# A change to a kernel

A Trainium2 kernel in raw Bass. Each change is traced through the code before it is run; then its result is given, and at the end why.

## The inputs

From the reference program:

~~~python
D_MODEL = 1024
BATCH = 1
SEQ = 256
DEPTH = 2
GRID_W = 64
CTX_LEN = 256
FOURIER_GROUPS = 4
FOURIER_GROUP_DIM = 128
FOURIER_DIM = FOURIER_GROUPS * FOURIER_GROUP_DIM
MLA_HEADS = 8
MLA_NOPE = 64
MLA_ROPE = 32
MLA_QK = MLA_NOPE + MLA_ROPE
MLA_V = 64
MLA_Q_LORA = 384
MLA_KV_LORA = 256
MLA_SCALE = MLA_QK ** -0.5
ROPE_PAIRS = MLA_ROPE // 4
ROPE_BASE = 10000.0
Q_BLOCK = 128
RWKV_HEADS = 8
RWKV_HEAD = 64
RWKV_DIM = RWKV_HEADS * RWKV_HEAD
DECAY_LORA = 64
AAA_LORA = 64
GATE_LORA = 128
RWKV_IN = 3 * RWKV_DIM + DECAY_LORA + AAA_LORA + GATE_LORA
GN_EPS = 64e-5
N_BRANCHES = 3
IN_SIZES = (FOURIER_DIM, MLA_Q_LORA, MLA_KV_LORA, MLA_ROPE, RWKV_IN, D_MODEL, D_MODEL, D_MODEL)
IN_DIM = FOURIER_DIM + MLA_Q_LORA + MLA_KV_LORA + MLA_ROPE + RWKV_IN + N_BRANCHES * D_MODEL
N_EXPERTS = 16
N_GROUPS = 4
EXPERTS_PER_GROUP = N_EXPERTS // N_GROUPS
GROUP_SCORE_TOPK = 2
TOP_K = 2
EXPERT_FF = 512
SHARED_FF = 512
NORM_EPS = 1e-6
F32 = jnp.float32
~~~

The reference program's inputs, by name, type and shape:

~~~text
x: float32 [1, 256, 1024]
c: float32 [1, 1024]
ctx: float32 [1, 256, 1024]
c_ctx: float32 [1024]
w_ada: float32 [2, 1024, 6144]
b_ada: float32 [2, 6144]
norm1_g: float32 [2, 1024]
norm2_g: float32 [2, 1024]
w_in: float32 [2, 1024, 6048]
q_norm_g: float32 [2, 384]
kv_norm_g: float32 [2, 256]
w_uq: float32 [2, 384, 768]
w_ukv: float32 [2, 256, 1024]
rwkv_mu: float32 [2, 1792]
rwkv_w0: float32 [2, 2, 512]
rwkv_w_up: float32 [2, 2, 64, 512]
rwkv_a0: float32 [2, 2, 512]
rwkv_a_up: float32 [2, 2, 64, 512]
rwkv_g_up: float32 [2, 128, 512]
rwkv_k_k: float32 [2, 512]
rwkv_k_a: float32 [2, 512]
rwkv_r_k: float32 [2, 8, 64]
rwkv_gn_g: float32 [2, 512]
rwkv_gn_b: float32 [2, 512]
w_proj_a: float32 [2, 512, 1024]
w_proj_b: float32 [2, 512, 1024]
w_proj_c: float32 [2, 512, 1024]
w_out: float32 [2, 1024, 1024]
router_w: float32 [1024, 16]
router_b: float32 [16]
exp_w_gate: float32 [2, 16, 1024, 512]
exp_w_up: float32 [2, 16, 1024, 512]
exp_w_down: float32 [2, 16, 512, 1024]
sh_w_gate: float32 [2, 1024, 512]
sh_w_up: float32 [2, 1024, 512]
sh_w_down: float32 [2, 512, 1024]
final_norm_g: float32 [1024]
~~~

## The kernel

This version passes the check below. Parts that the changes do not touch are left out, as marked.

~~~python
from contextlib import ExitStack
import math
import numpy as np
import concourse.bass as bass
from concourse import mybir
F32 = mybir.dt.float32
ALU = mybir.AluOpType
ACT = mybir.ActivationFunctionType
AX_X = mybir.AxisListType.X
P = 128
D = 1024
KD = D // P
DEPTH = 2
SEQ, CTX = 256, 256
T = SEQ + CTX
GRID_W = 64
FG, FGD = 4, 128
HEADS, NOPE, ROPE, VD = 8, 64, 32, 64
# ... lines 19 to 22 left out
RD = RH * RN
RJ = RD // P
RIN = 3 * RD + 64 + 64 + 128
RT = RIN // P
NE, NG, EPG, FF = 16, 4, 4, 512
# ... lines 28 to 31 left out
CH = 64
NCH = SEQ // CH
# ... lines 34 to 36 left out
NTAB = max(TILES)
ZEROS = 256
LEVELS = [2, 4, 8, 16, 32]
# ... lines 40 to 44 left out
VEC = {}
_n = 0
for _name, _w in (("n1", 8), ("n2", 8), ("bada", 48), ("qg", 3), ("kvg", 2), ("mu", RT), ("w0", 8), ("a0", 8),
                  ("kk", 4), ("ka", 4), ("rk", 4), ("gng", 4), ("gnb", 4)):
    VEC[_name] = _n
    _n += _w
NVEC = _n
# ... lines 52 to 59 stand in the diff
NCON = _n
NDFT = 2 * FGD + 4 * SEQ
HW = 3 * QK + 2 * NOPE
NSLOT = 3
N_ADA = 12
EARLY = 4
LATE = 2 * N_ADA - EARLY
L_SECOND = ("F", "Q", "KV", "DFT", "UKV")
L_THIRD = ("R", "K", "V", "WAG", "LORA") + tuple(f"MERGE{n}" for n in range(12)) + ("OUT0", "OUT1", "SG", "SU", "SD")
# ... lines 69 to 71 left out
LOAD = {x: n for n, x in enumerate(LOADS)}
assert all(LOAD[x, l] % NSLOT == n for l in range(DEPTH) for x, n in (("SG", 0), ("SU", 1), ("SD", 2), ("LORA", 0)))
def build(nc, xT, cT, vec, fng, rb, rw, w_ada, w_in, headw, w_ukv, lora, w_a, w_b, w_c, w_out,
# ... lines 75 to 77 left out
    with ExitStack() as ctx:
# ... lines 79 to 81 left out
        def sem(name):
            if name not in sems:
                sems[name] = ctx.enter_context(nc.semaphore(name))
            return sems[name]
        ps = ctx.enter_context(nc.psum_tensor("ps", [P, 8, 512], F32))
        X = sb("X", [P, KD, T])
# ... lines 88 to 100 left out
        total = sb("total", [P, 3, 2, RJ])
# ... lines 102 to 110 left out
        def con_(name, w=CH):
            return cons[:, CON[name]:CON[name] + w]
        ident, ones, hsum = con_("ident", P), con_("ones", P), con_("heads", P)
# ... lines 114 to 119 left out
        TOP = 7168
# ... lines 121 to 130 left out
        R, V, KK = (place(TOP + 2048 * n, 4) for n in range(3))
# ... lines 132 to 143 left out
                if taken[n] + units * 256 <= spare[n].shape[1]:
                    taken[n] += units * 256
                    return spare[n][:, taken[n] - units * 256:taken[n]]
            raise AssertionError("no room")
        def quads(x, n=1):
            x = x.rearrange("p (x j n) -> p x j n", x=n, n=CH)
            return x if n > 1 else x[:, 0]
# ... lines 151 to 157 stand in the diff
                 "Vt": [[quads(raw[d][:, 512 * p:512 * p + 256]) for d in range(2)] for p in range(2)],
                 "E3": [[ER[p][d][:, 0] for d in range(2)] for p in range(2)],
                 "Rq": [[ER[p][d][:, 1] for d in range(2)] for p in range(2)],
                 "Bt": [[quads(BK[p][d][:, 0:256]) for d in range(2)] for p in range(2)],
# ... lines 162 to 174 stand in the diff
        sets = [W2, W]
        MT_ = place(SETS, 4, D)
        YT = MT_
        HS = place(SETS + 4096, 4)
        XG, YG = place(SETS + 6144, 2, D), place(SETS + 8192, 2, D)
        XGT = place(SETS + 10240, KD, P)
        SIL, HID, HIDT = (place(SETS + 11264 + 512 * n, 1) for n in range(3))
# ... lines 182 to 192 left out
        batch_of = {n: m for m, (a, b) in enumerate(batches) for n in range(a, b)}
# ... lines 194 to 211 left out
        def handover(who, eng, ins=None):
# ... lines 213 to 231 left out
        def columns(k, d):
            s, c = k // NCH, k % NCH
            return slice((1 - s) * SEQ + (NCH - 1 - c if d else c) * CH, (1 - s) * SEQ + (NCH - 1 - c if d else c) * CH + CH)
        def streams(l, k):
            return k >= NCH or l < DEPTH - 1
        def readouts(l, k):
            return sum(streams(l_, k_) for l_ in range(DEPTH) for k_ in range(STEPS) if (l_, k_) <= (l, k))
        def states(l, k, d):
            return l * (2 * STEPS + 2) + 2 + max(0, 2 * k - 1 + d)
        def nth(N, d, per=1, n=0):
            return 2 * per * N + per * d + n + 1
        def level(N, n, d):
            return 2 * (len(LEVELS) * N + n) + d + 1
        def inverses(N, n, d):
            return 2 * ((len(LEVELS) + 1) * N + n) + d + 1
        def over_pairs(mask):
            return mask.unsqueeze(1).broadcast_to([P, RJ, mask.shape[1]])
        block = ctx.enter_context(nc.Block())
        @block.sync
        def _(sp):
# ... lines 252 to 255 left out
            def rows(ap, k):
# ... lines 257 to 270 left out
            for l in range(DEPTH):
# ... lines 272 to 310 left out
                if l == 0:
                    sp.wait_ge(sem("constants_set"), 4)
                    for at in range(0, D, ZEROS):
                        sp.dma_start(xg[:, at:at + ZEROS].rearrange("(n p) c -> p n c", p=P),
                                     zeros.unsqueeze(1).broadcast_to([P, NTAB + 1, ZEROS])).then_inc(sem("rows_zeroed"), 16)
# ... lines 316 to 345 left out
                pairs = pair_count(sp, l)
# ... lines 347 to 359 left out
        def _(pe):
            mm = nc.tensor.matmul
# ... lines 362 to 392 left out
            for l in range(DEPTH):
# ... lines 394 to 460 left out
                def rotate(i, b):
                    h = l * HEADS + 2 * i + b
                    pe.wait_ge(sem("heads_copied"), 2 * h + 2)
                    mm(ps[0:QK, 0, 0:SEQ], rot[0:QK, :], Qh[0:QK, b, 0:SEQ], start=True, stop=True)\
                        .then_inc(sem("query_turned"), 1)
                def attend(i, b, ahead):
# ... lines 467 to 471 left out
                    def scores(q):
                        k0, k1 = keys(q)
                        mm(ps[:, 3 + q % 2, k0:k1], Qh[0:QK, b, q * P:q * P + P], Kh[0:QK, b, k0:k1],
                           start=True, stop=True).then_inc(sem("scores_ready"), 1)
                    def values(q):
# ... lines 477 to 480 left out
                        for c in range(first, T // P):
                            ins = mm(ps[b * VD:b * VD + VD, 7, q * P:q * P + P],
# ... lines 483 to 487 left out
                    for q in range(n_q):
# ... lines 489 to 503 left out
                        if q:
                            values(q - 1)
                        if n is not None and n + 1 in (N_ADA, 2 * N_ADA):
                            batch_turned(batch_of[n], 2)
                    values(n_q - 1)
# ... lines 509 to 512 left out
                for o in range(RT):
                    n, j = ("R", "K", "V", "WAG")[o // 4], o % 4
# ... lines 515 to 521 left out
                for j in range(RJ):
                    pe.wait_ge(sem("key_squares"), RJ * l + j + 1)
                    mm(ps[:, j, :], hsum, B[0][:, j, :], start=True, stop=True).then_inc(sem("key_sums"), 1)
                loaded(pe, l, "LORA")
                pe.wait_ge(sem("decay_input"), 2 * (l + 1))
                for u in range(2 * RJ):
                    j, d = u // 2, u % 2
                    for half in range(2):
                        if 2 * u + half >= 4:
                            pe.wait_ge(sem("lora_gates"), 16 * l + 2 * u + half - 3)
                        mm(ps[:, 4 + (2 * u + half) % 4, :], slot(l, "LORA")[:, d * RD + j * P:d * RD + j * P + P], DA[:, half, :],
                           start=True, stop=True).then_inc(sem("lora_up"), 1)
# ... lines 534 to 597 stand in the diff
                        for d in range(2):
# ... lines 599 to 617 stand in the diff
                        correct(k - 1)
                    levels(k)
                correct(STEPS - 1)
                for d in range(2):
                    readout(STEPS - 1, d)
                for d in range(2):
                    update(STEPS - 1, d)
                handover("pe", pe)
                for j in range(RJ):
                    pe.wait_ge(sem("bonus_input"), RJ * l + j + 1)
                    mm(ps[:, 4 * (j % 2), 0:w], hsum, TS[:, 0, 0:w], start=True, stop=True)
                    mm(ps[:, 4 * (j % 2) + 1, 0:w], hsum, Y[:, j, 0:w], start=True, stop=True)
                    mm(ps[:, 4 * (j % 2) + 2, 0:w], slot(l, "LORA")[:, 1024 + j * P:1024 + j * P + P], GX[:, 0, 0:w],
                       start=True, stop=True).then_inc(sem("head_sums"), 1)
                    pe.wait_ge(sem("centred_squares"), RJ * l + j + 1)
                    mm(ps[:, 4 * (j % 2) + 3, 0:w], hsum, TS[:, 1, 0:w], start=True, stop=True).then_inc(sem("head_vars"), 1)
                handover("pe", pe)
                o = 24 * l
                for g in range(2):
                    for b, branch in enumerate((FO, AO, Y)):
# ... lines 638 to 649 left out
                for j in range(KD):
                    if j % 4 == 0:
                        loaded(pe, l, f"OUT{j // 4}")
                    product(j, w, weights(l, f"OUT{j // 4}", 512, j % 4), lambda k: M[:, k, 0:w], KD)\
# ... lines 654 to 658 left out
                for t in range(nt):
                    for k in range(KD):
                        ins = mm(ps[:, 7, t * NE:t * NE + NE], H[:, k, t * P:t * P + P], rws[:, k, :],
# ... lines 662 to 682 left out
                for t in range(nt):
                    for q in range(t + 1):
                        mm(ps[:, 7, t * NE:t * NE + NE], cons[:, CON["before"]:CON["before"] + P] if q == t else ones,
                           rt[2][:, q * NE:q * NE + NE], start=(q == 0), stop=(q == t))
                for t in range(nt):
                    ins = mm(ps[:, 7, 128:128 + NE], ones, rt[2][:, t * NE:t * NE + NE], start=(t == 0), stop=(t == nt - 1))
# ... lines 689 to 705 left out
                pairs = pair_count(pe, l)
# ... lines 707 to 757 left out
        def _(act):
# ... lines 759 to 763 left out
            def norm(w, l=0, n=None):
                nonlocal norms
                for k in range(0, KD, 2):
                    act.activation(H[:, k, 0:w], X[:, k, 0:w], ACT.Square).then_inc(sem("squares0"), 1)
# ... lines 768 to 784 left out
            for l in range(DEPTH):
# ... lines 786 to 789 left out
                for o, out_ in enumerate(dst):
                    act.wait_ge(sem("ina_ready"), 10 * l + o + 1)
                    act.copy(out_, ps[0:out_.shape[0], o % 8, 0:out_.shape[1]]).then_inc(sem("ina_copied"), 1)
                handover("act", act, act.copy(dummy[:, 1:2], epst[:, 0:1]))
                base = sum(four[:l])
                for u, (g, q) in enumerate((g, q) for g in range(FG) for q in range(four[l] // FG)):
                    act.wait_ge(sem("fourier_ready"), base + u + 1)
                    act.copy(FO[:, g, q * SEQ:q * SEQ + SEQ], ps[:, 2 + u % 2, 0:SEQ]).then_inc(sem("fourier_out"), 1)
# ... lines 798 to 811 left out
                def copy_head(i, b):
                    act.wait_ge(sem(f"heads_made{b}"), l * (HEADS // 2) + i + 1)
                    act.copy(Qh[0:QK, b, 0:w], ps[0:QK, 0, 0:w]).then_inc(sem("heads_copied"), 1)
                    act.copy(Kh[0:NOPE, b, :], ps[0:NOPE, 1, :]).then_inc(sem("heads_copied"), 1)
                def attend(i, b, ahead):
# ... lines 817 to 826 left out
                    for q in range(n_q):
# ... lines 828 to 832 left out
                        if n is not None and n + 1 in (N_ADA, 2 * N_ADA):
                            act.wait_ge(sem("ada_cols"), batch_of[n])
                            act.wait_ge(sem("ada_rows"), n + 1)
                            act.copy(ROW[:, 0, :], ps[:, 2, :]).then_inc(sem("ada_copied"), 1)
                        k0 = 0 if q < SEQ // P else SEQ
                        act.wait_ge(sem("probs_turned"), qbase + q + 1)
                        act.copy(PT[:, q % 2, k0:T], ps[:, 5 + q % 2, k0:T]).then_inc(sem("probs_copied"), 1)
                copy_head(0, 0)
                head_rounds(attend)
                handover("act", act, act.copy(dummy[:, 1:2], epst[:, 0:1]))
                for o in range(RT):
# ... lines 844 to 848 left out
                    act.copy(PP[:, o % 2, 0:n, 1:SEQ + 1], ps[:, o % 8, 0:n * SEQ].rearrange("p (s n) -> p s n", s=n))\
                       .then_inc(sem("rin_copied"), 1)
                handover("act", act, act.copy(dummy[:, 1:2], epst[:, 0:1]))
                for j in range(RJ):
                    act.wait_ge(sem("key_sums"), RJ * l + j + 1)
                    rsqrt(B[1][:, j, :], ps[:, j, :], 1, 1).then_inc(sem("key_rstd"), 1)
                act.copy(DA[64:128, 1, :], WA[64:128, 0, :])
                act.activation(DA[0:64, 0, :], WA[0:64, 0, :], ACT.Tanh).then_inc(sem("decay_input"), 1)
                act.activation(GX[:, 0, 0:w], GX[:, 0, 0:w], ACT.Sigmoid)
                for u in range(2 * RJ):
                    j, d = u // 2, u % 2
                    for half, (out_, v) in enumerate(((LW[d][:, j, :], "w0"), (TS[:, u % 2, :], "a0"))):
                        act.wait_ge(sem("lora_up"), 16 * l + 2 * u + half + 1)
                        if half and u >= 2:
                            act.wait_ge(sem("rates_used"), 8 * l + u - 1)
                        col = VEC[v] + d * RJ + j
                        act.activation(out_, ps[:, 4 + (2 * u + half) % 4, :], ACT.Sigmoid, bias=vecs[:, l, col:col + 1])\
                           .then_inc(sem("lora_gates"), 1)
                act.preload_act_table_set("natural_log_exp_and_others")
                handover("act", act, act.copy(dummy[:, 1:2], epst[:, 0:1]))
                flat = lambda x: x.rearrange("p j n -> p (j n)")
                part = lambda d, n, x: ps[:, 4 * d + n, 256 * x:256 * x + 256]
                def log_decays(k):
                    for d in range(2):
                        if k >= 2:
                            act.wait_ge(sem("rhs"), nth(l * STEPS + k - 2, d))
                        act.copy(TWICE["E3"][k % 2][d], LW[d][:, :, columns(k, d)]).then_inc(sem("decays"), 1)
                def decays(k, d):
                    act.wait_ge(sem("cumulated"), nth(l * STEPS + k, d))
                    act.activation(flat(TWICE["Rq"][k % 2][d]), flat(ONCE["L"][d]), ACT.Exp, scale=-DECAY)\
                       .then_inc(sem("exps"), 1)
                def decays_before(k, d):
                    act.wait_ge(sem("before"), nth(l * STEPS + k, d))
                    x = flat(TWICE["E3"][k % 2][d])
                    act.activation(x, x, ACT.Exp, scale=-DECAY).then_inc(sem("exps"), 1)
                def growths(k, d):
                    x = flat(ONCE["L"][d])
                    act.wait_ge(sem("exps"), nth(l * STEPS + k, d, 3, 1))
                    act.activation(x, x, ACT.Exp, scale=DECAY).then_inc(sem("exps"), 1)
# ... lines 888 to 895 stand in the diff
                    for d in range(2):
                        act.wait_ge(sem("rhs"), nth(N, d))
                        act.activation(flat(ONCE["RHS"][d]), part(d, 3, 0), ACT.Copy, scale=-1.0).then_inc(sem("rhs_copied"), 1)
                    for d in range(2):
                        act.wait_ge(sem("u"), nth(N, d))
                        act.copy(flat(ONCE["U"][d]), part(d, 3, 1)).then_inc(sem("u_copied"), 1)
                log_decays(0)
# ... lines 903 to 906 left out
                for k in range(STEPS):
                    N = l * STEPS + k
                    more = k + 1 < STEPS
                    turns(k)
                    if k:
                        correct(k - 1)
                    for n in range(len(LEVELS)):
# ... lines 914 to 919 stand in the diff
                            decays(k + 1, 0)
                        if more and n == 3:
                            decays_before(k + 1, 0)
                            growths(k + 1, 0)
                            decays(k + 1, 1)
                            decays_before(k + 1, 1)
                            growths(k + 1, 1)
                correct(STEPS - 1)
                handover("act", act, act.copy(dummy[:, 1:2], epst[:, 0:1]))
                for j in range(RJ):
                    act.wait_ge(sem("head_vars"), RJ * l + j + 1)
                    rsqrt(B[0][:, j, 0:w], ps[:, 4 * (j % 2) + 3, 0:w], RN, 2).then_inc(sem("head_rstd"), 1)
                handover("act", act, act.copy(dummy[:, 1:2], epst[:, 0:1]))
# ... lines 933 to 939 left out
                handover("act", act, act.copy(dummy[:, 1:2], epst[:, 0:1]))
                handover("act", act, act.copy(dummy[:, 1:2], epst[:, 0:1]))
# ... lines 942 to 945 left out
                for t in range(nt):
                    at = sum(nqt[:l]) + t
                    act.wait_ge(sem("tokens_turned"), at + 1)
                    for half in range(2):
                        act.copy(MT_[:, t, 512 * half:512 * half + 512], ps[:, 2 * (t % 2) + half, :])\
# ... lines 951 to 959 left out
                def copy_rows(b, count):
                    act.wait_ge(sem(f"rows_turned{b}"), count)
                    act.copy(XGT[:, 0:4, 0:tr], ps[:, 0, :].rearrange("p (k n) -> p k n", n=P)[:, :, 0:tr])\
# ... lines 963 to 966 left out
                pairs = pair_count(act, l)
# ... lines 968 to 972 left out
                with act.Fori(0, pairs) as i:
                    it = pairs_before + i
                    for b in range(2):
# ... lines 976 to 981 left out
                        act.copy(HIDT[:, 0, 0:groups * P], ps[:, 4, 0:groups * P]).then_inc(sem("hidden_copied"), 1)
                        act.wait_ge(sem("tile_half"), jt + 1)
                        act.wait_ge(sem("result_free"), jt + 1)
                        act.copy(YG[:, b, 0:(groups - 1) * 256], ps[:, 5, 0:(groups - 1) * 256]).then_inc(sem("result_copied"), 1)
                act.preload_act_table_set("natural_log_exp_and_others")
                pairs_before = pairs_before + pairs
                for b in range(2):
                    wait_apart(act, f"rows_loaded{b}", 16 * (pairs_before + (l + 1) * (2 - b)))
                handover("act", act, act.copy(dummy[:, 1:2], epst[:, 0:1]))
            norm(SEQ)
        @block.vector
        def _(dve):
# ... lines 994 to 998 left out
            def odd_squares(w):
                for k in range(1, KD, 2):
                    tt(H[:, k, 0:w], X[:, k, 0:w], X[:, k, 0:w], ALU.mult).then_inc(sem("squares1"), 1)
            def norm(w, l, n, between=None):
# ... lines 1003 to 1006 left out
                for k in range(KD):
                    tt(H[:, k, 0:w], X[:, k, 0:w], RS[:, 0, 0:w], ALU.mult).then_inc(sem("normed"), 1)
# ... lines 1009 to 1013 left out
            for l in range(DEPTH):
# ... lines 1015 to 1080 left out
                def attend(i, b, ahead):
# ... lines 1082 to 1104 left out
                    half = slice(b * VD, b * VD + VD)
                    dve.tensor_copy(AO[half, i, 0:w], ps[half, 7, 0:w])\
# ... lines 1107 to 1113 left out
                for o in range(RT):
                    dst = [R, K1, V][o // 4][:, o % 4, :] if o < 12 else (WA, GX)[o - 12][:, 0, :]
# ... lines 1116 to 1127 left out
                for j in range(RJ):
                    link(ts(KK[:, j, :], K1[:, j, :], vec_("kk", j), None, ALU.mult))
                    tt(B[0][:, j, :], KK[:, j, :], KK[:, j, :], ALU.mult).then_inc(sem("key_squares"), 1)
                for j in range(RJ):
                    dve.wait_ge(sem("key_rstd"), RJ * l + j + 1)
                    link(tt(KK[:, j, :], KK[:, j, :], B[1][:, j, :], ALU.mult))
                for u in range(2 * RJ):
# ... lines 1135 to 1141 left out
                flat = lambda x: x.rearrange("p j n -> p (j n)")
                half = lambda d, n, x: ps[:, 4 * d + n, 256 * x:256 * x + 256].rearrange("p (j n) -> p j n", n=CH)
                def cumulate(k, d):
                    N, p = l * STEPS + k, k % 2
                    lw, L, first = TWICE["E3"][p][d], ONCE["L"][d], TWICE["Rq"][p][d]
                    dve.wait_ge(sem("decays"), nth(N, d))
                    if N:
                        dve.wait_ge(sem("keys"), nth(N - 1, d))
                    if k >= 2 and streams(l, k - 2):
                        dve.wait_ge(sem("readout"), 2 * readouts(l, k - 2) - 1 + d)
                    if d == 0:
                        dve.tensor_tensor_scan(flat(L), con_("reset", RJ * CH), flat(lw), 0.0,
                                               ALU.mult, ALU.add).then_inc(sem("cumulated"), 1)
                    else:
                        link(dve.tensor_tensor_scan(flat(first), con_("reset", RJ * CH), flat(lw), 0.0,
                                                    ALU.mult, ALU.add))
                        link(tt(L, lw, first, ALU.subtract))
                        tt(L, L, first[:, :, CH - 1:CH].broadcast_to([P, RJ, CH]), ALU.add)\
                            .then_inc(sem("cumulated"), 1)
                def totals(k, d):
                    N, p = l * STEPS + k, k % 2
                    end = CH - 1 if d == 0 else 0
                    dve.wait_ge(sem("exps"), nth(N, d, 3))
                    dve.tensor_copy(total[:, k % 3, d, :].unsqueeze(2), TWICE["Rq"][p][d][:, :, end:end + 1])\
                       .then_inc(sem("totals"), 1)
                def operands(k, d):
# ... lines 1168 to 1191 stand in the diff
                    if k:
                        dve.wait_ge(sem("rhs"), nth(N - 1, d))
                    tt(ONCE["Gak"][d], half(d, 1, 0), over_pairs(con_(f"strict{d}")), ALU.mult).then_inc(sem("masked"), 1)
                def grow(k, n, d):
                    N, p = l * STEPS + k, k % 2
                    dve.wait_ge(sem("grown"), level(N, n, d))
                    if n < len(LEVELS) - 1:
                        both = XX[p][d].rearrange("p x j n -> p (x j n)")
                        tt(both, both, ps[:, 4 * d + 2, :], ALU.add).then_inc(sem("inverse"), 1)
                    else:
                        tt(TWICE["XT"][p][d], TWICE["XT"][p][d], half(d, 2, p), ALU.add).then_inc(sem("inverse"), 1)
                def read(k, d):
                    if streams(l, k):
                        dve.wait_ge(sem("readout"), 2 * readouts(l, k) - 1 + d)
                        y = Y[:, :, columns(k, d)]
                        link(tt(y, y, half(d, 1, 0), ALU.add))
                        dve.nop().then_inc(sem("read"), 1)
                def update(k, d):
                    N, p = l * STEPS + k, k % 2
                    state = ONCE["S"][d]
                    dve.wait_ge(sem("step"), nth(N, d))
                    link(tt(state, state, half(d, 0, 0), ALU.add))
                    tt(state, state, total[:, k % 3, d, :].unsqueeze(2).broadcast_to([P, RJ, CH]), ALU.mult)\
# ... lines 1215 to 1221 left out
                for k in range(STEPS):
# ... lines 1223 to 1227 left out
                    for n in range(len(LEVELS)):
# ... lines 1229 to 1260 left out
                for j in range(RJ):
                    bank = 4 * (j % 2)
                    dve.wait_ge(sem("head_sums"), RJ * l + j + 1)
# ... lines 1264 to 1269 left out
                    dve.wait_ge(sem("head_rstd"), RJ * l + j + 1)
# ... lines 1271 to 1300 left out
                wide = lambda x, n, q: x[:, 0:n].unsqueeze(2).broadcast_to([P, n, q])
                prio = cons[:, CON["prio"]:CON["prio"] + NE]
# ... lines 1303 to 1369 left out
                link(tt(rt[5][:, 0:NTAB // 2], over_.rearrange("p (n b) -> p n b", b=2)[:, :, 0],
                        upto[:, NE - 1:NE].broadcast_to([P, NTAB // 2]), ALU.is_lt))
# ... lines 1372 to 1374 left out
                for j in range(KD):
                    dve.wait_ge(sem("down_ready"), KD * l + j + 1)
                    for s in range(nt // 2):
                        x = X[:, j, s * SEQ:s * SEQ + SEQ]
# ... lines 1379 to 1387 left out
                pairs = pair_count(dve, l)
                copy_rows(0, pairs_before + l + 2)
                with dve.Fori(0, pairs) as i:
# ... lines 1391 to 1399 left out
                for t in range(nt):
# ... lines 1401 to 1406 left out
                    for k in range(KD):
                        x = X[:, k, t * P:t * P + P]
# ... lines 1409 to 1411 left out
                pairs_before = pairs_before + pairs
            odd_squares(SEQ)
            dve.wait_ge(sem("rstd"), 2 * DEPTH + 1)
            for k in range(KD):
                ins = stt(H[:, k, 0:SEQ], X[:, k, 0:SEQ], fngs[:, k:k + 1], RS[:, 0, 0:SEQ], ALU.mult, ALU.mult)
# ... lines 1417 to 1419 left out
        def _(pool):
            tt = pool.tensor_tensor
            over = lambda: handover("pool", pool, pool.memset(dummy[:, 2:3], 0.0))
            for n, eps in enumerate((EPS, 1e-12, GN_EPS)):
                pool.memset(epst[:, n:n + 1], eps).then_inc(sem("constants_set"), 1)
            pool.memset(zeros, 0.0).then_inc(sem("constants_set"), 1)
            for n, (name, count) in enumerate((
# ... lines 1427 to 1432 left out
            for l in range(DEPTH):
# ... lines 1434 to 1436 left out
                    ins = pool.memset(PP[:, :, :, col:col + 1], 0.0)
                ins.then_inc(sem("rin_padded"), 1)
                over()
                pool.memset(Y[:, :, :], 0.0)
                for d in range(2):
                    pool.memset(ONCE["S"][d], 0.0).then_inc(sem("state"), 1)
# ... lines 1443 to 1455 stand in the diff
                def decays_before(k, d):
                    N = l * STEPS + k
                    pool.wait_ge(sem("cumulated"), nth(N, d))
                    x = TWICE["E3"][k % 2][d]
                    tt(x, ONCE["L"][d], x, ALU.subtract).then_inc(sem("before"), 1)
                def queries(k, d):
                    if not streams(l, k):
                        return
                    N = l * STEPS + k
                    pool.wait_ge(sem("totals"), nth(N, d))
                    pool.wait_ge(sem("exps"), nth(N, d, 3))
                    x = TWICE["Rq"][k % 2][d]
                    tt(x, R[:, :, columns(k, d)], x, ALU.mult).then_inc(sem("queries"), 1)
                for d in range(2):
                    decays_before(0, d)
                for d in range(2):
                    queries(0, d)
                for k in range(STEPS):
                    more = k + 1 < STEPS
                    for n in range(len(LEVELS)):
# ... lines 1476 to 1479 left out
                    if more:
                        decays_before(k + 1, 1)
                        for d in range(2):
                            queries(k + 1, d)
# ... lines 1484 to 1499 left out
                pairs = pair_count(pool, l)
                with pool.Fori(0, pairs) as i:
# ... lines 1502 to 1522 left out
                pairs_before = pairs_before + pairs
            over()
def constants():
    con = np.zeros((P, NCON), np.float64)
    def put(name, a):
        con[0:a.shape[0], CON[name]:CON[name] + a.shape[1]] = a
    part = np.arange(P)
    put("ident", np.eye(P))
    put("ones", np.ones((P, P)))
    put("groups", part[:, None] % 32 == np.arange(32)[None])
    put("heads", (part[:, None] // RN == part[None] // RN) * 1.0)
    rot = np.zeros((QK, QK))
    half = ROPE // 4
    for axis in range(2):
        for n in range(half):
            first = NOPE + axis * 2 * half + n
            rot[first + half, first] = -1.0
            rot[first, first + half] = 1.0
    put("rot", rot)
    a, b = np.arange(P)[:, None] % CH, np.arange(CH)[None]
    put("minus0", -1.0 * (a < b))
    put("minus1", -1.0 * (a > b))
    put("incl0", a <= b)
    put("incl1", a >= b)
    put("strict0", a < b)
    put("strict1", a > b)
    def level(n):
        return (a // (2 * n) == b // (2 * n)) & (a // n != b // n)
# ... lines 1551 to 1557 stand in the diff
    put("before", part[:, None] < part[None])
    put("over", np.tile(np.arange(NTAB) - NE, (P, 1)))
    put("first", np.tile(np.arange(NTAB) * (np.arange(NTAB) < NE), (P, 1)))
    put("nth", np.tile(np.arange(NE), (P, 1)))
    put("prio", np.tile(np.arange(NE, 0, -1.0), (P, 1)))
    t = np.arange(SEQ)
    inv = (10000.0 ** (-np.arange(half, dtype=np.float32) / np.float32(half))).astype(np.float32)
    ang = np.stack([t // GRID_W, t % GRID_W], -1).astype(np.float32)[..., None] * inv
# ... lines 1566 to 1574 left out
def kernel(**inputs):
# ... lines 1576 to 1579 left out
    def cols(x):
# ... lines 1581 to 1583 left out
    xT = cols(tok).transpose(0, 2, 1).reshape(P, KD * T)
    cT = cols(np.stack([a["c"][0], a["c_ctx"]])).transpose(0, 2, 1).reshape(P, KD * 2)
# ... lines 1586 to 1588 left out
    vec = np.concatenate([cols(x) for x in parts], 2).reshape(P, L * NVEC)
# ... lines 1590 to 1593 left out
    arrays = dict(
        xT=xT, cT=cT, vec=vec, fng=cols(a["final_norm_g"]), rb=np.tile(a["router_b"][None], (P, 1)),
# ... lines 1596 to 1609 left out
~~~

## The check

Each version is built for the chip and then run in the instruction-level simulator with its race detector on. The run must end, and the outputs must be finite and agree with the reference within bounds. A version can fail by a data race, a semaphore race, a deadlock, NaN or inf, wrong values, a read of memory that it has not written, or a refusal by the build. The simulator fills memory that was never written with NaN and refuses most reads of bytes that still belong to an earlier tile.

## Change 1, to the kernel above

~~~diff
--- before.py
+++ after.py
@@ -52,8 +52,8 @@
 CON = {}
 _n = 0
 for _name, _w in (("ident", P), ("ones", P), ("groups", 32), ("heads", P), ("rot", P), ("minus0", CH), ("minus1", CH),
-                  ("incl0", CH), ("incl1", CH), ("strict0", CH), ("strict1", CH), ("pair0", CH), ("pair1", CH), ("eye", CH),
-                  ("lev1", CH), *((f"lev{b}", CH) for b in LEVELS), ("reset", RJ * CH), ("prio", NE),
+                  ("incl0", CH), ("incl1", CH), ("strict0", CH), ("strict1", CH), ("pair0", CH), ("pair1", CH), ("pair2", CH), ("eye", CH),
+                  *((f"lev{b}", CH) for b in LEVELS), ("reset", RJ * CH), ("prio", NE),
                   ("before", P), ("over", NTAB), ("first", NTAB), ("nth", NE), ("cos", SEQ), ("sin", SEQ)):
     CON[_name] = _n
     _n += _w
@@ -151,7 +151,6 @@
         inv = [piece(3) for d in range(2)]
         raw = [piece(3) for d in range(2)]
         XX = [[quads(inv[d][:, 256 * p:256 * p + 512], 2) for d in range(2)] for p in range(2)]
-        MV = [[raw[d][:, 256 * p:256 * p + 512] for d in range(2)] for p in range(2)]
         ER = [[quads(piece(2), 2) for d in range(2)] for p in range(2)]
         BK = [[piece(2) for d in range(2)] for p in range(2)]
         TWICE = {"XT": [[quads(inv[d][:, 512 * p:512 * p + 256]) for d in range(2)] for p in range(2)],
@@ -162,13 +161,12 @@
                  "Kt": [[quads(BK[p][d][:, 256:512]) for d in range(2)] for p in range(2)]}
         for name in ("Grb", "Grk"):
             TWICE[name] = [[quads(piece(1)) for d in range(2)] for p in range(2)]
-        ONCE = {"X": [quads(inv[d][:, 256:512]) for d in range(2)], "M": [quads(raw[d][:, 256:512]) for d in range(2)],
+        ONCE = {"X": [quads(inv[d][:, 256:512]) for d in range(2)], "P": [quads(raw[d][:, 256:512]) for d in range(2)],
                 "L": [quads(piece(1, (3,))) for d in range(2)]}
-        ONCE["P"] = ONCE["M"]
-        for name in ("bE2", "bKk", "MT", "Gak", "RHS", "S"):
+        for name in ("bE2", "bKk", "MT", "Gak", "RHS", "S", "BT0", "BT1"):
             ONCE[name] = [quads(piece(1)) for d in range(2)]
         ONCE["U"] = ONCE["RHS"]
-        BTS = [ONCE[name] for name in ("bE2", "bKk", "bE2", "bKk", "MT")]
+        BTS = [ONCE[name] for name in ("BT0", "BT1", "BT0", "BT1", "MT")]
         M, SG = place(TOP, 8), place(TOP + 4096, 2)
         TM = place(TOP + 5120, 1)
         W2 = work[:, 0:SETS].rearrange("p (s n) -> p s n", s=NSLOT)
@@ -534,64 +532,72 @@
                 handover("pe", pe)
                 def part(d, n, x):
                     return ps[:, 4 * d + n, 256 * x:256 * x + 256].rearrange("p (j n) -> p j n", n=CH)
-                def heads(out, *terms):
+                def heads(signal, *products):
                     for j in range(RJ):
-                        for n, (lhs, rhs) in enumerate(terms):
-                            for h in range(2):
-                                hh = slice(CH * h, CH * h + CH)
-                                ins = mm(out[hh, j], lhs[hh, j, :], rhs[hh, j], start=(n == 0), stop=(n == len(terms) - 1))
-                    return ins
+                        for n in range(len(products[0]) - 1):
+                            for out, *terms in products:
+                                lhs, rhs, held, made = terms[n]
+                                for h in range(2):
+                                    rows, cols = (slice(CH * (h ^ x), CH * (h ^ x) + CH) for x in (held, made))
+                                    ins = mm(out[cols, j], lhs[rows, j, :], rhs[rows, j], start=(n == 0),
+                                             stop=(n == len(terms) - 1))
+                                if signal and j == RJ - 1 and n == len(terms) - 1:
+                                    ins.then_inc(sem(signal), 1)
                 eye = con_("eye").unsqueeze(1).broadcast_to([P, RJ, CH])
+                both = range(2)
                 def gather(k):
                     N, p = l * STEPS + k, k % 2
                     wide = 2 if streams(l, k) else 1
-                    for d in range(2):
+                    for d in both:
                         pe.wait_ge(sem("keys"), nth(N, d))
                         if N:
                             pe.wait_ge(sem("inverse"), inverses(N - 1, 5, d))
-                        heads(part(d, 2, 1 - p), (TWICE["E3"][p][d], ONCE["bE2"][d]))
-                        heads(part(d, 2, p), (V[:, :, columns(k, d)], eye))
-                        heads(part(d, 3, 0), (ONCE["bE2"][d], eye))
-                        heads(part(d, 3, 1), (ONCE["bKk"][d], eye)).then_inc(sem("grams"), 1)
-                        if streams(l, k):
-                            pe.wait_ge(sem("queries"), 2 * readouts(l, k) - 1 + d)
+                    heads(None, *((part(d, 2, 1 - p), (TWICE["E3"][p][d], ONCE["bE2"][d], 0, d)) for d in both))
+                    heads("coupled", *((part(d, 2, p), (ONCE["bE2"][d], TWICE["E3"][p][d], 0, d)) for d in both))
+                    for d in both:
                         if k >= 2:
                             pe.wait_ge(sem("state"), states(l, k - 1, d))
                         if N:
                             pe.wait_ge(sem("masked"), nth(N - 1, d))
                         if k >= 2 and streams(l, k - 2):
                             pe.wait_ge(sem("read"), 2 * readouts(l, k - 2) - 1 + d)
-                        for n, name in enumerate(("bE2", "bKk")):
-                            heads(ps[:, 4 * d + n, 0:256 * wide].rearrange("p (x j n) -> p j x n", x=wide, n=CH),
-                                  (ONCE[name][d], ER[p][d][:, 0:wide].rearrange("p x j n -> p j x n")))\
-                                .then_inc(sem("grams"), 1)
+                    for d in both:
+                        heads(None, (part(d, 3, 0), (ONCE["bE2"][d], eye, 0, 0)))
+                        heads("turns", (part(d, 3, 1), (ONCE["bKk"][d], eye, 0, 0)))
+                    for d in both:
+                        if streams(l, k):
+                            pe.wait_ge(sem("queries"), 2 * readouts(l, k) - 1 + d)
+                            heads(None, (part(d, 0, 1), (ONCE["bE2"][d], TWICE["Rq"][p][d], 0, 0)))
+                        heads("grams", (ps[:, 4 * d + 1, 0:256 * wide].rearrange("p (x j n) -> p j x n", x=wide, n=CH),
+                                        (ONCE["bKk"][d], ER[p][d][:, 0:wide].rearrange("p x j n -> p j x n"), 0, 0)))
                 def correct(k):
                     N, p = l * STEPS + k, k % 2
-                    for d in range(2):
+                    for d in both:
                         pe.wait_ge(sem("state"), states(l, k, d))
                         pe.wait_ge(sem("masked"), nth(N, d))
+                        pe.wait_ge(sem("values_held"), nth(N, d))
                         if k + 1 < STEPS:
-                            pe.wait_ge(sem("turned"), nth(N + 1, d, 2, 1))
-                        heads(part(d, 3, 0), (TWICE["E3"][p][d], ONCE["S"][d]), (ONCE["Gak"][d], TWICE["Vt"][p][d]))\
-                            .then_inc(sem("rhs"), 1)
-                    for d in range(2):
+                            pe.wait_ge(sem("turned"), nth(N + 1, d))
+                    heads("rhs", *((part(d, 3, 0), (TWICE["E3"][p][d], ONCE["S"][d], 0, d),
+                                    (ONCE["Gak"][d], TWICE["Vt"][p][d], 0, d)) for d in both))
+                    for d in both:
                         pe.wait_ge(sem("rhs_copied"), nth(N, d))
                         pe.wait_ge(sem("inverse"), inverses(N, 5, d))
-                        heads(part(d, 3, 1), (TWICE["XT"][p][d], ONCE["RHS"][d])).then_inc(sem("u"), 1)
+                    heads("u", *((part(d, 3, 1), (TWICE["XT"][p][d], ONCE["RHS"][d], d, 0)) for d in both))
                 def readout(k, d):
                     N, p = l * STEPS + k, k % 2
                     pe.wait_ge(sem("u_copied"), nth(N, d))
                     if k + 1 < STEPS:
                         pe.wait_ge(sem("masked"), nth(N + 1, d))
-                    heads(part(d, 1, 0), (ONCE["S"][d], TWICE["Rq"][p][d]), (ONCE["U"][d], TWICE["Grb"][p][d]),
-                          (TWICE["Vt"][p][d], TWICE["Grk"][p][d])).then_inc(sem("readout"), 1)
+                    heads("readout", (part(d, 1, 0), (ONCE["S"][d], TWICE["Rq"][p][d], 0, 0),
+                                      (ONCE["U"][d], TWICE["Grb"][p][d], 0, 0), (TWICE["Vt"][p][d], TWICE["Grk"][p][d], 0, 0)))
                 def update(k, d):
                     N, p = l * STEPS + k, k % 2
                     pe.wait_ge(sem("u_copied"), nth(N, d))
                     if k + 1 < STEPS:
-                        pe.wait_ge(sem("masked"), nth(N + 1, d))
-                    heads(part(d, 0, 0), (TWICE["Bt"][p][d], ONCE["U"][d]), (TWICE["Kt"][p][d], TWICE["Vt"][p][d]))\
-                        .then_inc(sem("step"), 1)
+                        pe.wait_ge(sem("values_held"), nth(N + 1, d))
+                    heads("step", (part(d, 0, 0), (TWICE["Bt"][p][d], ONCE["U"][d], 0, 0),
+                                   (TWICE["Kt"][p][d], TWICE["Vt"][p][d], 0, 0)))
                 def levels(k):
                     N, p = l * STEPS + k, k % 2
                     for n in range(len(LEVELS)):
@@ -599,19 +605,23 @@
                             pe.wait_ge(sem("blocks"), level(N, n, d))
                             pe.wait_ge(sem("inverse"), inverses(N, n, d))
                             if n == 0:
-                                pe.wait_ge(sem("turned"), nth(N, d, 2, 1))
+                                pe.wait_ge(sem("turned"), nth(N, d))
                                 if k:
                                     pe.wait_ge(sem("u_copied"), nth(N - 1, d))
-                            heads(part(d, 3, 0), (BTS[n][d], ONCE["X"][d])).then_inc(sem("joined"), 1)
+                            heads("joined", (part(d, 3, 0), (BTS[n][d], ONCE["X"][d], d, d)))
                         if k and n in (1, 2) and streams(l, k - 1):
                             readout(k - 1, n - 1)
                         if k and n in (3, 4):
                             update(k - 1, n - 3)
+                        if n == 0:
+                            for d in both:
+                                pe.wait_ge(sem("masked"), nth(N, d))
+                                heads("values", (part(d, 0, 0), (V[:, :, columns(k, d)], eye, 0, 0)))
                         for d in range(2):
                             pe.wait_ge(sem("joined_copied"), level(N, n, d))
                             if n < len(LEVELS) - 1:
-                                heads(part(d, 2, 1 - p), (TWICE["XT"][p][d], ONCE["P"][d]))
-                            heads(part(d, 2, p), (ONCE["P"][d], TWICE["XT"][p][d])).then_inc(sem("grown"), 1)
+                                heads(None, (part(d, 2, 1 - p), (TWICE["XT"][p][d], ONCE["P"][d], d, d)))
+                            heads("grown", (part(d, 2, p), (ONCE["P"][d], TWICE["XT"][p][d], d, d)))
                 for k in range(STEPS):
                     gather(k)
                     if k:
@@ -888,8 +898,7 @@
                 def turns(k):
                     N, p = l * STEPS + k, k % 2
                     for d in range(2):
-                        act.wait_ge(sem("grams"), nth(N, d, 3))
-                        act.copy(MV[p][d], ps[:, 4 * d + 2, :]).then_inc(sem("turned"), 1)
+                        act.wait_ge(sem("turns"), nth(N, d))
                         act.copy(BK[p][d], ps[:, 4 * d + 3, :]).then_inc(sem("turned"), 1)
                 def correct(k):
                     N = l * STEPS + k
@@ -914,6 +923,10 @@
                         for d in range(2):
                             act.wait_ge(sem("joined"), level(N, n, d))
                             act.copy(flat(ONCE["P"][d]), part(d, 3, 0)).then_inc(sem("joined_copied"), 1)
+                        if n == 0:
+                            for d in range(2):
+                                act.wait_ge(sem("values"), nth(N, d))
+                                act.copy(flat(TWICE["Vt"][k % 2][d]), part(d, 0, 0)).then_inc(sem("values_held"), 1)
                         if more and n == 0:
                             log_decays(k + 1)
                         if more and n == 2:
@@ -1168,24 +1181,22 @@
                     N, p = l * STEPS + k, k % 2
                     dve.wait_ge(sem("exps"), nth(N, d, 3, 2))
                     if k:
-                        dve.wait_ge(sem("joined"), level(N - 1, 3, d))
+                        dve.wait_ge(sem("grams"), nth(N - 1, d))
                     tt(TWICE["E3"][p][d], KK[:, :, columns(k, d)], TWICE["E3"][p][d], ALU.mult)
                     tt(ONCE["bKk"][d], KDs[d][:, :, columns(k, d)], ONCE["L"][d], ALU.mult)
                     tt(ONCE["bE2"][d], B[d][:, :, columns(k, d)], ONCE["L"][d], ALU.mult).then_inc(sem("keys"), 1)
                 def begin(k, d):
                     N, p = l * STEPS + k, k % 2
-                    mt, x, xt = ONCE["MT"][d], ONCE["X"][d], TWICE["XT"][p][d]
-                    dve.wait_ge(sem("grams"), nth(N, d, 3, 1))
-                    tt(mt, half(d, 0, 0), over_pairs(con_(f"minus{d}")), ALU.mult).then_inc(sem("coupling"), 1)
-                    dve.wait_ge(sem("turned"), nth(N, d, 2))
-                    link(tt(x, ONCE["M"][d], over_pairs(con_(f"pair{d}")), ALU.mult))
-                    dve.wait_ge(sem("coupling"), nth(N, d))
-                    link(tt(xt, mt, over_pairs(con_("lev1")), ALU.mult))
+                    dve.wait_ge(sem("coupled"), nth(N, d))
+                    tt(ONCE["MT"][d], half(d, 2, p), over_pairs(con_(f"minus{d}")), ALU.mult).then_inc(sem("coupling"), 1)
+                    pairs = con_("pair0" if p != d else "pair1", 2 * CH).rearrange("p (x n) -> p x n", x=2)
+                    link(tt(XX[p][d], ps[:, 4 * d + 2, :].rearrange("p (x j n) -> p x j n", x=2, n=CH),
+                            pairs.unsqueeze(2).broadcast_to([P, 2, RJ, CH]), ALU.mult))
                     eye = con_("eye").unsqueeze(1).unsqueeze(1).broadcast_to([P, 2, RJ, CH])
                     tt(XX[p][d], XX[p][d], eye, ALU.add).then_inc(sem("inverse"), 1)
                 def masks(k, d):
                     N, p = l * STEPS + k, k % 2
-                    dve.wait_ge(sem("grams"), nth(N, d, 3, 2))
+                    dve.wait_ge(sem("grams"), nth(N, d))
                     if streams(l, k):
                         tt(TWICE["Grb"][p][d], half(d, 0, 1), over_pairs(con_(f"incl{d}")), ALU.mult)
                         tt(TWICE["Grk"][p][d], half(d, 1, 1), over_pairs(con_(f"incl{d}")), ALU.mult)
@@ -1443,13 +1454,10 @@
                 over()
                 def blocks(k, n, d):
                     N = l * STEPS + k
-                    if n == 0:
+                    if n < 2:
                         pool.wait_ge(sem("coupling"), nth(N, d))
-                    elif n == 1:
-                        pool.wait_ge(sem("grams"), nth(N, d, 3, 2))
                     else:
                         pool.wait_ge(sem("joined"), level(N, n - 2, d))
-                        pool.wait_ge(sem("inverse"), inverses(N, 0, d))
                     if n == len(LEVELS) - 1:
                         pool.wait_ge(sem("blocks"), level(N, n - 1, d))
                     tt(BTS[n][d], ONCE["MT"][d], over_pairs(con_(f"lev{LEVELS[n]}")), ALU.mult).then_inc(sem("blocks"), 1)
@@ -1551,7 +1559,7 @@
     put("pair0", -1.0 * ((a > b) & level(1)))
     put("pair1", -1.0 * ((a < b) & level(1)))
     put("eye", a == b)
-    put("lev1", level(1))
+    put("pair2", -1.0 * ((a > b) & level(1)))
     for n in LEVELS:
         put(f"lev{n}", level(n))
     put("reset", np.tile((np.arange(RJ * CH) % CH != 0) * 1.0, (P, 1)))
~~~

### Trace

1. Hunks in order.
- CON: "lev1" leaves and "pair2" enters after "pair1"; both are CH wide, so NCON is unchanged.
- Buffers: MV and ONCE["M"] go. P stays at raw[256:512]. BT0 and BT1 are added (2 names x 2 d x 1 unit). BTS no longer aliases bE2/bKk.
- PE: `heads` takes (out, terms) products with `held`/`made` half swaps. gather, correct, readout, update and levels are rewritten. New semaphores are coupled, turns, values and values_held; grams drops to one per (N,d), turned to one.
- ACT: the MV copy goes and a Vt copy is added at n == 0.
- DVE: operands waits on grams; begin reads bank 4d+2 directly; masks waits on grams.
- Pool: the waits in blocks change.
- constants: "pair2" is put, "lev1" is dropped.

2. Masks in begin. XX[0] is inv[0:512] = (XT, X); XX[1] is inv[256:768] = (X, XT). gather puts bE2^T E3 in part(d,2,p) (XT side) and E3^T bE2 in part(d,2,1-p) (X side), so the bank layout equals the XX layout. The old code needed pair{d} on X and minus{d}*lev1 on XT: pair1 for d=0, pair0 for d=1. The table is consecutive pair0, pair1, pair2=pair0.
- d=0,p=0 needs (pair1, pair0): `p != d` is false, start pair1, gives (pair1, pair2).
- d=0,p=1 needs (pair0, pair1): start pair0.
- d=1,p=0 needs (pair0, pair1): start pair0.
- d=1,p=1 needs (pair1, pair0): start pair1.
All four agree. The shapes are [P,2,RJ,CH] on each side, with a single PSUM input.

3. Half swap. Does d=1 stay consistent? Coupled and M use (0,1), so MT, X and XT hold head h^1 in half h. The masks depend on `% CH` only and are indifferent. Joined and grown use (d,d): rows h^1, cols h^1, still swapped. rhs uses (0,d) for both terms, so RHS is swapped. u uses (d,0): XT and RHS are read at rows h^1 and written at cols h, so U is normal. readout and update use (0,0) on normal operands. The algebra closes.

4. Tile legality. d=1 uses row 64 to column 0 and the reverse. The Trainium skill's tensor page takes row tile and column tile from the operands' start partitions, and 0 and 64 are allowed. Could two row tiles hit one bank x quadrant together? In rhs, d=0 writes bank 3 and d=1 bank 7; within bank 7, quadrants 2-3 come only from row half 0 and 0-1 only from half 1. Bank 7 is next written by u from other row halves, after `rhs_copied`; then by joined after `u_copied`. Bank 6 changes from (h,h^1) to (h^1,h^1) only after `inverse(N,0,1)`. No overlap remains.

5. Accumulation. rhs runs j, then n, then d. For each d, start (n=0) and stop (n=1) of one j are adjacent within its bank; start of j+1 clears bits only of finished columns. The signal fires at j == 3 and last n, d=0 then d=1, matching nth = 2N+d+1. After d=0's signal only bank 7 is written, so the ACT read of bank 3 is clear of it.

6. Bank 4d+2. gather(k) waits `inverses(N - 1, 5, d)` for both d before writing. begin reads after coupled(N,d), which follows all M matmuls. The next write is grown n=0, behind inverse(N,0,d). Closed.

7. Bank 4d+3. turns are written after levels(k-1), where joined_copied(N-1,4,d) and u_copied(N-2,d) were waited. ACT copies the bank, increments turned to nth(N,d); correct(k-1) waits turned nth(N-1+1,d) and levels waits nth(N,d). The count is one per (N,d) on both sides.

8. Bank 4d, the new sharing. Grb goes to part(0,1), V^T to part(0,0), step to part(0,0). Values of k are issued after masked(N,d), the last of the DVE mask reads, and ACT copies them then. update(k-1,d) writes part(0,0) behind values_held nth(N,d). DVE update reads after step. Gather(k+1) writes bank 0 behind state(l,k,d), i.e. update(k-1). First trip: gather(1) waits no values_held(0). Can it meet the ACT read? PE waited joined_copied(0,1,d), and ACT, a strict FIFO per the Trainium skill's PSUM page, issues the Vt copies before the n=1 joined copies. Ordered. The last update(7,d) is behind correct(7), which waits values_held(7,d).

9. Vt[p]. Who writes it before the first read? ACT at n == 0, as TWICE["Vt"][k % 2], flat 256 columns; the first reader, correct(k), waits `values_held`. The overwrite at k+2 follows update(k), run in levels(k+1), before values(k+2) is issued. Raw[256:512] is now only P. Closed.

10. operands. `grams` nth(N-1,d) replaces joined level 3. bE2 and bKk are read in gather(k-1) by M, coupled, turns, Grb, grams; grams for d is the last. Only the old BTS alias needed level 3. E3[p] from k-2 is guarded by rhs in log_decays and then exps.

11. blocks. BT0 at N was last read by joined(N-1,2), BT1 by joined(N-1,3). Pool waits coupling(N,d), which DVE gives after coupled(N,d), issued after levels(N-1). n=2 and 3 wait joined(N,0) and (N,1). n=4 rewrites MT in place; begin no longer reads MT for XT, so the dropped inverse wait protected a read that is gone. The next DVE write of MT follows coupled(N+1), after joined(N,4).

12. Waits in a cycle? PE in levels n=0 now needs masked(N,0) and masked(N,1) before grown(N,0). masks needs grams(N,d) and rhs(N-1,d), both issued earlier by gather(k) and correct(k-1). grams needs queries(k), from Pool before its blocks(k). ACT copies joined n=0, then values, in the order PE produces them. The remaining condition is that DVE calls masks(k,·) before grow(k,0,·). Old readout only forced masks(k,0) before grow(k,1,·). The call lines are left out, so this cannot be settled; five unseen lines stand before the level loop, where both begin and masks would fit.

13. Space. Four more pieces of 256 fp32, 4 KiB per partition, come from `spare`, whose sizes are left out; the total cannot be formed.

14. Weighing. No printed line gives a race, wrong value or count mismatch. The riskiest new access is the V transpose into part(d,0,0), closed by `pe.wait_ge(sem("masked"), nth(N, d))` before it and `values_held` nth(N + 1, d) in update. What remains open is the unseen place of masks (a deadlock if late) and the room in `spare`. The forecast is a pass.

Verdict before the run: it passes the check (chance of passing: 72 in 100).

### Result

The version passed the check. It also gave the right result on a Trainium2 chip.

## Why change 1 passed

A near version failed with a data race:

~~~text
PsumBankConflict: PSUM bank conflict (core 0): PE WRITE(ps) and the earlier Activation READ(ps) both use PSUM bank 0, partitions 0-31, and nothing orders them: the earlier instruction is Activation instruction #193 and engine PE is only synchronized with Activation instructions through #192.
Prior Instruction I-12490 : ACT TensorCopy wait:S[turns]>=1 out=[dt.float32@memory_set+39424:[[41216, 128], [1, 256]]] in=[dt.float32@ps_set:[[4096, 128], [1, 256]]]  update:S[turned]++1
[cut]
~~~

From that version to this one (the hunks that bear on the fault; 2 others are left out):

~~~diff
--- before.py
+++ after.py
@@ -563,5 +563,4 @@
                             pe.wait_ge(sem("read"), 2 * readouts(l, k - 2) - 1 + d)
                     for d in both:
-                        heads(None, (part(d, 0, 0), (V[:, :, columns(k, d)], eye, 0, 0)))
                         heads(None, (part(d, 3, 0), (ONCE["bE2"][d], eye, 0, 0)))
                         heads("turns", (part(d, 3, 1), (ONCE["bKk"][d], eye, 0, 0)))
@@ -596,5 +596,5 @@
                     pe.wait_ge(sem("u_copied"), nth(N, d))
                     if k + 1 < STEPS:
-                        pe.wait_ge(sem("masked"), nth(N + 1, d))
+                        pe.wait_ge(sem("values_held"), nth(N + 1, d))
                     heads("step", (part(d, 0, 0), (TWICE["Bt"][p][d], ONCE["U"][d], 0, 0),
                                    (TWICE["Kt"][p][d], TWICE["Vt"][p][d], 0, 0)))
@@ -614,4 +614,8 @@
                         if k and n in (3, 4):
                             update(k - 1, n - 3)
+                        if n == 0:
+                            for d in both:
+                                pe.wait_ge(sem("masked"), nth(N, d))
+                                heads("values", (part(d, 0, 0), (V[:, :, columns(k, d)], eye, 0, 0)))
                         for d in range(2):
                             pe.wait_ge(sem("joined_copied"), level(N, n, d))
@@ -896,5 +900,4 @@
                     for d in range(2):
                         act.wait_ge(sem("turns"), nth(N, d))
-                        act.copy(flat(TWICE["Vt"][p][d]), part(d, 0, 0)).then_inc(sem("turned"), 1)
                         act.copy(BK[p][d], ps[:, 4 * d + 3, :]).then_inc(sem("turned"), 1)
                 def correct(k):
@@ -921,4 +924,8 @@
                             act.wait_ge(sem("joined"), level(N, n, d))
                             act.copy(flat(ONCE["P"][d]), part(d, 3, 0)).then_inc(sem("joined_copied"), 1)
+                        if n == 0:
+                            for d in range(2):
+                                act.wait_ge(sem("values"), nth(N, d))
+                                act.copy(flat(TWICE["Vt"][k % 2][d]), part(d, 0, 0)).then_inc(sem("values_held"), 1)
                         if more and n == 0:
                             log_decays(k + 1)
~~~

The weak place is bank 4d: Grb in `part(d, 0, 1)`, the state step and the turned V in `part(d, 0, 0)` share it.

In the near version `gather` turned V into `part(d, 0, 0)` ahead of `"turns"`. ACT copied it in `turns`, while PE went on to write into the same bank with no wait on `turned`. The message names Activation instruction #193, waiting for `turns`>=1 and reading 256 columns of `ps`, against a PE write in bank 0. It does not name the PE instruction. Likely it is the Grb product, the next PE write to that bank. Different columns do not help: the message judges by bank and partitions, as does the Trainium skill's PSUM page.

The passing version issues V in `levels` at n == 0, after `pe.wait_ge(sem("masked"), nth(N, d))`, so Grb has been written and read. ACT's copy raises `values_held`. The next PE write to the bank, `update(k - 1, ...)`, waits for that count, and `gather(k + 1)` follows through `state`. At k = 0 there is no such update. There PE has waited for `joined_copied` of level 1, which in-order ACT gives after both V copies.

The bank rule comes from the message and the skill page; the ordering comes from the code.

The trace in hindsight. The forecast was right. Step 8 decided it: it followed the bank 4d writers through `masked`, `values_held` and `state`, and closed the first trip, where `gather(1)` has no `values_held` wait, by the `joined_copied` order. It did not single out Grb against the ACT copy, the likely pair in the near version, but its order covers that pair.

One step has a false detail. Step 4 says that `u` writes bank 7 from other row halves than `rhs`. For d = 1, `rhs` has (held, made) = (0, 1) and `u` has (1, 0), and both take row half 1 to column half 0 and row half 0 to column half 1. The row half in bank 7 changes with `rhs`, after `turned` (at the last step after `joined_copied`), and with `joined` at (1, 1), after `u_copied`, so the step's conclusion stands.

The pass settles two doubts left on unprinted lines: the place of the `masks` call against `grow(k, 0, ·)` in step 12, and the room in `spare` for four more 1 KiB pieces in step 13. The chip run separately gave the right result.

To carry over. When a product is moved into a PSUM bank that another product also fills, check that each engine's read of the bank is ordered before the next PE write anywhere in that bank and its partitions, other columns included, and check the first trip apart.
